# A change to a kernel

A Trainium2 kernel in raw Bass. Each change is traced through the code before it is run; then its result is given, and at the end why.

## The inputs

From the reference program:

~~~python
D_MODEL = 1024
BATCH = 1
SEQ = 256
DEPTH = 2
MEM_LEN = 256
N_BRANCHES = 4
MIX_WIDTH = D_MODEL // N_BRANCHES
HEAD_DIM = 64
MIX_HEADS = MIX_WIDTH // HEAD_DIM
NSA_CMP_LEN = 32
NSA_CMP_STRIDE = 16
NSA_SLC_LEN = 64
NSA_TOP_N = 8
NSA_WINDOW = 512
Q_BLOCK = 128
FORCE_BONUS = 1e4
N_BUCKETS = 32
MAX_DISTANCE = 128
RET_CHUNK = 128
ROPE_BASE = 10000.0
RET_NORM_EPS = 1e-5
RWKV_DECAY_LORA = 32
RWKV_AAA_LORA = 32
RWKV_GATE_LORA = 64
RWKV_GN_EPS = 64e-5
RWKV_SIZES = (MIX_WIDTH, MIX_WIDTH, MIX_WIDTH, RWKV_DECAY_LORA, RWKV_AAA_LORA, RWKV_GATE_LORA)
RWKV_COLS = sum(RWKV_SIZES)
CONV_WIDTH = 3
XA_HEADS = 4
XA_HEAD_DIM = D_MODEL // XA_HEADS
D_FF = 4 * D_MODEL
IN_SIZES = (MIX_WIDTH, 6 * HEAD_DIM, 3 * MIX_HEADS, 4 * MIX_WIDTH, RWKV_COLS, 3 * MIX_WIDTH, N_BRANCHES * D_MODEL)
IN_COLS = sum(IN_SIZES)
RMS_EPS = 1e-6
NEG_INF = -1e30
DEPTH_2 = 1
D_MIX = D_MODEL
SB_HEAD_DIM = 64
D_SB = D_MIX // 2
SB_HEADS = D_SB // SB_HEAD_DIM
BLOCK_Q = 128
LRU_BLOCKS = 4
def setup_inputs(seed=0):
    out = dict(first_inputs(seed))
    for name, value in second_inputs(seed + 1).items():
        if name != "x":
            out[name + "_2"] = value
    return out
def setup_inputs(seed=0):
    import zlib
    import numpy as np
    out = dict(_drawn_inputs(seed))
    spreads = {}
    factors = {'nsa_cmp_pe': 4.692,
     'ret_norm_g': 5.121,
     'rwkv_w2': 3.081,
     'rwkv_a0': 2.768,
     'rwkv_k_k': 5.525,
     'rwkv_k_a': 4.495,
     'rwkv_ln_g': 5.468,
     'rwkv_ln_b': 5.367,
     'ln_xa_pre': 2.763,
     'ln_xa_post': 2.814,
     'ln_mlp_pre': 2.766,
     'ln_mlp_post': 2.922,
     'q_norm_g_2': 8.0,
     'k_norm_g_2': 6.375,
     'lru_conv_b_2': 6.573,
     'lru_wa_2': 2.692,
     'lru_ba_2': 22.869,
     'lru_bx_2': 8.0,
     'conf_dw_b_2': 5.305,
     'conf_ln_g_2': 4.628,
     'conf_ln_b_2': 64.0,
     'conf_pw_b_2': 6.47,
     'norm2_g_2': 4.125}
    for name, (base, spread) in spreads.items():
        noise = np.random.default_rng([zlib.crc32(name.encode()), seed]).standard_normal(out[name].shape)
        drawn = base * np.exp(spread * noise) if base else spread * noise
        out[name] = jnp.asarray(drawn.astype(out[name].dtype))
    for name, factor in factors.items():
        out[name] = (out[name] * factor).astype(out[name].dtype)
    return out
~~~

## The kernel

This version passes the check below. Parts that the changes do not touch are left out, as marked.

~~~python
import collections
import itertools
import math
from contextlib import ExitStack
import numpy as np
import concourse.bass as bass
from concourse import mybir
F32 = mybir.dt.float32
FR = mybir.dt.float32r
ALU = mybir.AluOpType
ACT = mybir.ActivationFunctionType
AX = mybir.AxisListType
MUL, ADD, SUB, MAX = ALU.mult, ALU.add, ALU.subtract, ALU.max
# ... lines 14 to 18 left out
MORE = 2
# ... lines 20 to 23 left out
        self.at, self.n = {}, 0
# ... lines 25 to 67 left out
    half = 32
# ... lines 69 to 93 left out
    for nm, v in (("eps6", 1e-6), ("eps5", 1e-5), ("eps64", 64e-5), ("tiny", 1e-36)):
# ... lines 95 to 111 left out
def pieces():
    big, wide, half = [(8, 256)] * 2, [(4, 512)] * 2, [(2, 1024)] * 2
# ... lines 114 to 116 left out
        out += [big] * 8 + [half] * 2 + [wide] * 2 + [big] * 4 + [wide] * 4 + [big] + ([big, wide] * 7) + [wide]
    out += [big] * 3 + [wide] + [big] + [[(16, 128)] * 4] + [wide] * 2
# ... lines 119 to 124 stand in the diff
class Count:
    def __init__(self, sem):
        self.sem, self.n = sem, 0
        self.way, self.at = "both", {"both": {}, "few": {}, "many": {}}
    def __call__(self, *name):
        self.n += 1
        self.at[self.way][name] = self.n
        return 1
    def mark(self, *name):
        self.at[self.way][name] = self.n
# ... lines 135 to 137 left out
class Nothing:
    def then_inc(self, sem, n):
        return self
class Seq:
    def __init__(self, eng=None):
        self.e, self.seen = eng, {}
    def wait_ge(self, sem, value):
        if value > self.seen.get(sem.name, 0):
            self.seen[sem.name] = value
            if self.e is not None:
                self.e.wait_ge(sem, value)
# ... lines 149 to 178 left out
    def memset(self, o, v):
        return Nothing() if self.e is None else self.e.memset(o, v)
    def dma_start(self, o, a):
        return Nothing() if self.e is None else self.e.dma_start(o, a)
class Banks:
    def __init__(self):
        self.now = {"turn": list(range(8)), "had": {}}
    def take(self, name):
        b = self.now["turn"].pop(0)
# ... lines 188 to 193 stand in the diff
        return b, before
    def give(self, b):
        self.now["turn"].append(b)
# ... lines 197 to 200 left out
def build(nc, W, CW, CS, CO, PR, PR2, GB, x_in, mem_in, out, scratch, bias_d, gate_d):
    ctx = ExitStack()
    with ctx:
# ... lines 204 to 221 left out
        psum = ctx.enter_context(nc.psum_tensor("psum", [128, 8, 512], F32))
        def sem(name):
            return ctx.enter_context(nc.semaphore(name))
        s_pe, s_act, s_dve, s_pool = sem("tensor_done"), sem("scalar_done"), sem("vector_done"), sem("pool_done")
        s_const, s_par, s_x, s_once = sem("const_in"), sem("par_in"), sem("x_in"), sem("once_in")
        s_w = [sem(f"weights_in{n}") for n in range(RING + 2 * MORE)]
        s_hank, s_bias, s_cmp, s_rope, s_decay = (sem(n) for n in ("hankel", "bias_in", "cmp_in", "rope_in", "decay_in"))
        s_gate = [sem(f"gate_out{n}") for n in range(2)]
        s_gin = [sem(f"gate_in{n}") for n in range(4)]
        s_gain, s_post, s_mem, s_par2, s_out = (sem(n) for n in ("gain_in", "post_in", "mem_in", "par2_in", "out_done"))
        P, A, V, G = Count(s_pe), Count(s_act), Count(s_dve), Count(s_pool)
        engines = (P, A, V, G)
        banks = collections.defaultdict(int)
        freed = {}
        def C(name):
            o, n = SHAPE_COLS.at[name]
            return cst[:, o:o + n]
# ... lines 239 to 255 left out
        def half(b, q=None):
            v = psum[:, b, :].rearrange("p (q n) -> p q n", q=2)
            return v if q is None else v[:, q, :]
        def heads4(b):
# ... lines 260 to 265 stand in the diff
        def al(*dims, of=arena):
            n = int(np.prod(dims))
            o = ar["n"]
            ar["n"] += n
            assert ar["n"] <= ar["top"], (ar["n"], ar["top"])
            v = of[:, o:o + n]
            if len(dims) == 2:
                v = v.rearrange("p (a b) -> p a b", a=dims[0])
            if len(dims) == 3:
                v = v.rearrange("p (a b c) -> p a b c", a=dims[0], b=dims[1])
            return v
# ... lines 277 to 283 left out
        for l in range(2):
# ... lines 285 to 287 left out
            if l == 0:
                m0.bm = al(4, 384)
# ... lines 290 to 292 left out
            ar["n"] = ARENA - 2564
# ... lines 294 to 300 stand in the diff
            L.vg, L.gt, L.Xc = al(2, 140), al(2, 12), al(32, 47)
            L.ck, L.kcmp, L.VB = al(2, 64), al(16), al(4, 64)
            L.S = {(br, t): (al(4, 128 * (t + 1)), al(4, 4)) for br in (1, 2) for t in range(2)}
            L.BC, L.Sc, L.st, L.pcT = al(8, 15), al(8, 32), al(8, 4), al(2, 128)
            L.pT = {}
            for br in (1, 2):
# ... lines 307 to 339 left out
            L.tmp4, L.gth, L.cs = al(2, 256), al(2, 256), al(2, 256)
            L.dec, L.att, L.rk, L.rv = al(4, 384), al(4, 384), al(2, 256), al(2, 256)
# ... lines 342 to 347 stand in the diff
            L.Gt, L.mg, L.mt = al(32, 256), al(8, 256), al(8, 256)
# ... lines 349 to 361 left out
        b2 = Place()
        b2.n1 = norm_place()
        ar["n"] = 0
        b2.zx, b2.xg, b2.vv, b2.zu = al(2, 259), al(2, 256), al(2, 512), al(2, 286)
        b2.yc = [al(4, 256), b2.zx.rearrange("p a b -> p (a b)")[:, 0:512].rearrange("p (a b) -> p a b", a=2), al(2, 256)]
        b2.zq, b2.k, b2.rk, b2.qg = al(8, 256), al(4, 256), al(2, 2, 4), al(4)
        b2.never = al(384)
        b2.st = [[al(2, 384) for _ in range(2)] for _ in range(3)]
        b2.rec = [al(2, 256) for _ in range(5)] + [al(2, 8), al(4)]
        b2.cnf = [al(2, 256), al(2, 256), al(1, 256)]
        b2.q = [b2.rec[3], b2.rec[4]]
        b2.sq, b2.rb = b2.rec[1], b2.rec[2]
# ... lines 374 to 394 left out
        mo.mk, mo.posm, mo.flg = al(2, 32), al(2, 32), al(4)
# ... lines 396 to 404 left out
        mo.gp = al(2, 32, 2, of=rounded)
# ... lines 406 to 422 left out
        for way in ("few", "many"):
            times = [0] * len(slots)
            for u in range(n_units):
                n, had = slot_of(u)
                m = u - n_ring - RING
                if way == "few" and m >= MORE:
                    n = (m + RING) % len(slots)
                    n = n if n >= RING else (n_ring + n) % RING
                    had = u - len(slots) if m >= 2 * MORE else None
# ... lines 432 to 440 left out
        def before(u):
# ... lines 442 to 448 left out
        def parts(u):
            k, w = units[u]
            if P.way == "few" and u >= n_ring:
                hi, lo = uppers[(u - n_ring) % 6], lows[slot_at["few", u]]
            else:
                hi, lo = hls[u % 3][:, 0:2048], hls[u % 3][:, 2048:4096]
            return tuple(x[:, 0:k * w].rearrange("p (k n) -> p k n", k=k) for x in (hi, lo))
        def raw(u):
# ... lines 457 to 460 left out
        def tensor(pe, branch):
            turn = Banks()
            now = {"unit": 0}
            def bank(*name, keep=False):
                b, before = turn.keep(name) if keep else turn.take(name)
                if before in freed:
                    of, n = freed[before]
# ... lines 468 to 473 stand in the diff
                    ins = pe.matmul(o, a, b, start and i == 0, stop and i == n - 1, skip)
                return ins
            def mm3(o, ops, start=True, stop=True):
                n = len(ops)
                for i, ((ah, al_), (bh, bl)) in enumerate(ops):
# ... lines 479 to 482 left out
            def unit():
                u = now["unit"]
                now["unit"] = u + 1
                pe.wait_ge(s_dve, V["lo", u])
                return u, *parts(u)
            def proj(rhs, *name):
# ... lines 489 to 491 left out
                for q in range(n):
                    cs = slice(128 * q, 128 * q + 128)
# ... lines 494 to 522 left out
            def tok_out(lhs, *name, between=None, ready=None):
# ... lines 524 to 532 left out
                for i in range(2):
                    u, _, _ = unit()
                    if ready:
                        for kk in range(2):
                            pe.wait_ge(s_dve, V[ready[0], 2 * i + kk, ready[1]])
# ... lines 538 to 545 left out
                two = [unit()[0] for _ in range(2)]
# ... lines 547 to 563 left out
            def stats(src, *name):
                b = bank(*name)
                mm(psum[:, b, :], [(C("bones"), flat(src))]).then_inc(s_pe, P(*name))
# ... lines 567 to 577 left out
            for l in range(2):
# ... lines 579 to 586 left out
                if l == 0:
# ... lines 588 to 591 left out
                    for h in range(4):
                        b = bank("bias", h)
                        mm(psum[:, b, 0:384], [(C("rev"), m0.hank[:, h, :])]).then_inc(s_pe, P("bias", h))
# ... lines 595 to 606 left out
                pe.wait_ge(s_dve, V["Xc", l])
                mm(psum[0:47, b, 0:64], [(L.Xc[:, i, :], L.cw[:, i, :]) for i in range(32)]).then_inc(s_pe, P("cmp", l))
# ... lines 609 to 622 stand in the diff
                            b = bank("pT", br, t, kc, l)
                            pe.wait_ge(s_dve, V["p", br, t, l])
                            for h in range(4):
                                ins = pe.transpose(psum[:, b, 128 * h:128 * h + 128],
                                                   L.S[br, t][0][:, h, 128 * kc:128 * kc + 128], C("ident"))
                            ins.then_inc(s_pe, P("pT", br, t, kc, l))
                scores(1, L.ksT, "ksT")
                b = bank("ckT", l)
                pe.wait_ge(s_act, A["ck", l])
                pe.transpose(psum[:, b, 0:15], flat(L.ck[0:15]), C("ident")[0:15, 0:15]).then_inc(s_pe, P("ckT", l))
# ... lines 633 to 644 stand in the diff
                fill()
                b = bank("pcT", l)
                pe.wait_ge(s_dve, V["pc", l])
                for t in range(2):
                    ins = pe.transpose(psum[:, b, 128 * t:128 * t + 128], flat(L.Sc[:, 4 * t:4 * t + 4, :]), C("ident"))
# ... lines 650 to 672 left out
                for i in (0, 2):
                    b = bank("rot", i, l)
                    pe.wait_ge(s_act, A["raw", i, l])
                    mm(psum[:, b, :], [(C("rot"), flat(L.raw[:, i:i + 2, :]))]).then_inc(s_pe, P("rot", i, l))
# ... lines 677 to 687 stand in the diff
                for j in range(2):
                    b = bank("ro", j, l)
                    pe.wait_ge(s_dve, V["att", 3, l])
# ... lines 691 to 697 left out
                    ins.then_inc(s_pe, P("ro", j, l))
                warm(6)
                pe.wait_ge(s_act, A["ro", 1, l])
                stats(L.ro, "rmean", l)
                fill()
                pe.wait_ge(s_dve, V["rsq", l])
# ... lines 704 to 710 stand in the diff
                        for j in range(2):
# ... lines 712 to 725 stand in the diff
                    pe.wait_ge(s_dve, V["Am", 0, c, l])
                    for h in range(4):
                        ins = pe.transpose(psum[:, b, 128 * h:128 * h + 128], L.Am[c][:, h, :], C("ident"))
# ... lines 729 to 751 left out
                def r_of(c):
                    b = bank("R", c, l)
                    pe.wait_ge(s_act, A["tm", "v", l])
                    pe.wait_ge(s_dve, V["Mm" if c else "M", l])
# ... lines 756 to 808 left out
                for m in BRANCHES:
                    u, wh, wl = unit()
                    for jj in range(4):
                        b = bank("merge", m, jj, l)
                        pe.wait_ge(s_dve, V["oT", m, l])
                        for q in range(2):
                            cs = slice(256 * jj + 128 * q, 256 * jj + 128 * q + 128)
# ... lines 816 to 830 left out
                for t in range(2):
                    for hp in range(2):
# ... lines 833 to 838 left out
                        ins.then_inc(s_pe, P("sx", t, hp, l))
# ... lines 840 to 867 left out
                def down(g):
                    two = {}
# ... lines 870 to 892 left out
            def keys_var(i):
                b = bank("kvar", i)
                pe.wait_ge(s_dve, V["ksq", i])
                for t in range(2):
                    for j in range(2):
                        c = 4 * t + 2 * j
                        ins = mm(psum[:, b, c:c + 2], [(b2.cnf[1][:, j, 128 * t:128 * t + 128], C("bones")[:, 0:128:64])])
                ins.then_inc(s_pe, P("kvar", i))
# ... lines 901 to 911 stand in the diff
                for e in range(2):
                    b = bank("cum", hg, e)
                    mm(psum[:, b, 0:256], [(C("tri_ge"), lk[:, e, 0:256])], stop=False, skip=True)
                    mm(psum[:, b, 128:256], [(C("ones"), lk[:, e, 256:384])], start=False, skip=True)
                    mm(psum[:, b, 256:384], [(C("tri_ge"), lk[:, e, 256:384])]).then_inc(s_pe, P("cum", hg, e))
# ... lines 917 to 928 left out
            def group_norm(i, n, sqa):
                b = bank("gn", i)
                pe.wait_ge(s_dve, V["gnsq", i])
                mm(psum[:, b, 0:256], [(C("ones"), sqa[:, j, :]) for j in range(n)]).then_inc(s_pe, P("gn", i))
# ... lines 933 to 986 left out
            mm(psum[:, b, 0:256], [(C("ones"), cu[:, j, :]) for j in range(2)]).then_inc(s_pe, P("cmean"))
# ... lines 988 to 990 left out
            mm(psum[:, b, 0:256], [(C("ones"), ct1[:, j, :]) for j in range(2)]).then_inc(s_pe, P("cvar"))
# ... lines 992 to 1008 left out
            rt = R("rt").rearrange("p (k n) -> p k n", k=8)
# ... lines 1010 to 1016 left out
            pe.wait_ge(s_dve, V["mk"])
            mm(psum[:, b, 0:32], [(C("s_lt_t"), mo.mk[:, 0, :])])
            mm(psum[:, b, 32:64], [(C("ones"), mo.mk[:, 0, :]), (C("s_lt_t"), mo.mk[:, 1, :])])
            mm(psum[:, b, 64:96], [(C("ones"), mo.mk[:, 0, :]), (C("ones"), mo.mk[:, 1, :])]).then_inc(s_pe, P("counts"))
            def few():
# ... lines 1022 to 1057 left out
                def turn_(e):
# ... lines 1059 to 1063 left out
                    ins.then_inc(s_pe, P("turn", e))
# ... lines 1065 to 1119 left out
            def many():
                def expert_in(e):
                    for nm in ("dg", "du"):
                        two = [unit() for _ in range(2)]
                        for i in (0, 2):
                            b = bank(nm, e, i)
                            for q in range(2):
                                cs = slice(128 * (i + q), 128 * (i + q) + 128)
# ... lines 1128 to 1151 left out
        def scalar(ac, branch):
            now = {"unit": 0, "split": 0}
# ... lines 1154 to 1157 left out
            def copy(o, a, *name):
                act(o, a, ACT.Copy, *name)
            def gone(*name):
                freed[name] = (A, A.n)
# ... lines 1162 to 1166 left out
            def upper():
# ... lines 1168 to 1172 left out
                if before(v) >= 0:
                    ac.wait_ge(s_pe, P["unit", before(v)])
# ... lines 1175 to 1211 left out
            for l in range(2):
# ... lines 1213 to 1259 left out
                copy(L.ksT, half(banks["kcks", l], 1), "ksT", l)
# ... lines 1261 to 1270 stand in the diff
                copy(L.kwT, half(banks["kw", l], 0), "kwT", l)
# ... lines 1272 to 1285 left out
                def exps(br):
                    for t in range(2):
                        Sp, f = L.S[br, t]
                        for hp in range(2):
                            ac.wait_ge(s_dve, V["smax", br, t, hp, l])
                            for h in (2 * hp, 2 * hp + 1):
                                act(Sp[:, h, :], Sp[:, h, :], ACT.Exp, "sexp", br, t, l, bias=f[:, h, 1:2], acc=f[:, h, 2:3])
                def turn_p(br):
                    for t in range(2):
                        for kc in range(t + 1):
                            key = ("pT", br, t, kc, l)
                            ac.wait_ge(s_pe, P[key])
# ... lines 1298 to 1344 left out
                for j in range(2):
                    ac.wait_ge(s_pe, P["ro", j, l])
# ... lines 1347 to 1430 left out
                for t in range(2):
                    for hp in range(2):
                        i = 4 * t + 2 * hp
                        ac.wait_ge(s_dve, V["sxmax", t, hp, l])
# ... lines 1435 to 1438 left out
                def values(j):
                    for t in range(2):
                        key = ("vx", j, l, t)
                        ac.wait_ge(s_pe, P[key])
# ... lines 1443 to 1448 left out
                for mc in range(2):
                    for h in range(4):
                        key = ("pxT", mc, h, l)
                        ac.wait_ge(s_pe, P[key])
# ... lines 1453 to 1529 left out
            for i in (0, 2):
# ... lines 1531 to 1540 left out
                if i:
                    ac.wait_ge(s_dve, V["zq", 0])
# ... lines 1543 to 1630 left out
            def few():
# ... lines 1632 to 1636 left out
                def pair(b):
                    return flat(psum[:, b:b + 2, :])
# ... lines 1639 to 1648 left out
                def turn_(e):
                    ac.wait_ge(s_pe, P["turn", e])
# ... lines 1651 to 1709 left out
        def vector(ve, branch):
            now = {"unit": 0, "split": 0}
            def tt(o, a, b, op, *name, after=True):
                if after:
                    ve.wait_ge(s_dve, V.n)
                ve.tensor_tensor(o, a, b, op).then_inc(s_dve, V(*name))
# ... lines 1716 to 1719 left out
            def stt(o, a, s, b, op0, op1, *name, after=True):
                if after:
                    ve.wait_ge(s_dve, V.n)
                ve.scalar_tensor_tensor(o, a, s, b, op0, op1).then_inc(s_dve, V(*name))
            def copy(o, a, *name):
                ve.wait_ge(s_dve, V.n)
                ve.tensor_copy(o, a).then_inc(s_dve, V(*name))
# ... lines 1727 to 1732 left out
            def mset(o, v, *name):
                ve.wait_ge(s_dve, V.n)
                ve.memset(o, v).then_inc(s_dve, V(*name))
# ... lines 1736 to 1738 left out
            def gone(*name):
                freed[name] = (V, V.n)
# ... lines 1741 to 1747 left out
            def lower_part():
# ... lines 1749 to 1752 left out
                hi, lo = parts(v)
                ve.wait_ge(s_act, A["hi", v])
                tt(lo, raw(v), hi.bitcast(F32), SUB, "lo", v, after=False)
            def norm(src, n, t, *name):
                ve.wait_ge(s_act, A[(*name, "sq", t, 0)])
                ts(n.rs[:, 4 + t:5 + t], n.rs[:, 2 * t:2 * t + 1], 1.0 / 1024, 1e-6, MUL, ADD, *name, "ms", t)
                ve.wait_ge(s_act, A[(*name, "rt", t)])
# ... lines 1760 to 1765 left out
            def norm_cut(dst, t, *name, full=None):
                for j in range(2):
                    sl = (slice(None), slice(4 * j, 4 * j + 4), slice(128 * t, 128 * t + 128))
                    pv = heads4(banks[(*name, t, j)])
                    ve.wait_ge(s_act, A[(*name, "hi", t, j)])
# ... lines 1771 to 1774 left out
            def post(gb, n, rs, tmp, t, *name):
                ve.wait_ge(s_act, A[(*name, "sq", t, 0)])
                ts(rs[:, 4 + t:5 + t], rs[:, 2 * t:2 * t + 1], 1.0 / 1024, 1e-6, MUL, ADD, *name, "ms", t)
                ve.wait_ge(s_act, A[(*name, "rt", t)])
# ... lines 1779 to 1788 left out
            for l in range(2):
# ... lines 1790 to 1809 left out
                def fill(n=1):
                    for _ in range(n):
# ... lines 1812 to 1817 left out
                        elif kind == "u":
                            mset(L.u[:, :, 0:2], 0.0)
                            ve.wait_ge(s_pe, P["u", l])
                            ve.wait_ge(s_act, A["bc", 2, l])
                            tt(L.u[:, :, 2:258], half(banks["u", l]), L.bc[:, 2:4, :], MUL, "u", l)
# ... lines 1823 to 1829 stand in the diff
                ve.wait_ge(s_act, A["kcT", l])
                for e in range(2):
                    es = slice(64 * e, 64 * e + 64)
                    for q in range(2):
                        tt(L.Xc[es, 16 * q:16 * q + 16, 32 * e:32 * e + 15],
                           L.kcT[es, 16 * q:16 * q + 240].rearrange("p (n l) -> p l n", l=16),
# ... lines 1836 to 1842 left out
                def scores(br):
                    for t in range(2):
# ... lines 1845 to 1857 stand in the diff
                    for t in range(2):
                        Sp, f = L.S[br, t]
                        ve.wait_ge(s_act, A["sexp", br, t, l])
                        rec(f[:, :, 3:4], f[:, :, 2:3])
                        tt(f[:, :, 3:4], f[:, :, 3:4], gtv[:, t, :, br:br + 1], MUL)
                        tt(Sp, Sp, wide(f[:, :, 3:4], 128 * (t + 1)), MUL, "p", br, t, l)
                scores(1)
                fill()
                for t in range(2):
                    o = 31 + 128 * (1 - t)
                    copy(L.BC[:, 4 * t:4 * t + 4, :], L.bm[:, :, o:o + 16 * 14 + 1:16])
                mset(flat(L.Sc), 0.0)
                scores(2)
                shares(1)
# ... lines 1872 to 1879 stand in the diff
                red(st[:, :, 1:2], Sv, ADD)
                rec(st[:, :, 1:2], st[:, :, 1:2])
                for t in range(2):
                    ts4 = slice(4 * t, 4 * t + 4)
                    stt(st[:, ts4, 1:2], gtv[:, t, :, 0:1], C("rowf")[:, t:t + 1], st[:, ts4, 1:2], MUL, MUL)
                tt(Sv, Sv, wide(st[:, :, 1:2], 15), MUL, "pc", l)
                shares(2)
                fill(2)
                for j in range(2):
                    ve.wait_ge(s_act, A["onsa", j, l])
                    lower((oT[0][0][:, j, :], oT[0][1][:, j, :]), psum[:, banks["onsa", j, l], 0:256], "oT", 0, l)
# ... lines 1891 to 1897 stand in the diff
                    stt(L.zf[:, i, :], L.zf[:, i, :], R(f"mu{l}")[:, i:i + 1], L.zr[:, i, 1:257], MUL, ADD, "zf", l)
                for j in range(2):
                    ts(L.kk[:, j, :], L.k[:, j, :], R(f"k_k{l}")[:, j:j + 1], None, MUL, None)
                tt(L.t1, L.kk, L.kk, MUL, "kksq", l)
# ... lines 1902 to 1907 left out
                cos, sin = (L.cs[:, i:i + 1, :].broadcast_to([128, 2, 256]) for i in range(2))
                ve.wait_ge(s_rope, 16 * (l + 1))
                for i in (0, 2):
                    rw = L.raw[:, i:i + 2, :]
                    ve.wait_ge(s_pe, P["rot", i, l])
                    tt(L.tmp4, half(banks["rot", i, l]), sin, MUL)
# ... lines 1914 to 1922 stand in the diff
                ve.wait_ge(s_act, A["a2", l])
                ts(L.lw, L.lw, -ce, -ce, MUL, ADD)
                ts(L.aa, L.aa, 0.5, 0.5, MUL, ADD, after=False)
                for i in range(4):
                    scan(L.cl[:, i, :], C("ones"), L.lwc[:, i, :])
# ... lines 1928 to 1941 left out
                stt(L.kk, L.t2, 1e12, L.kk, ALU.min, MUL)
                ve.wait_ge(s_act, A["Em", l])
# ... lines 1944 to 1950 stand in the diff
                ve.wait_ge(s_pe, P["bonus", l])
# ... lines 1952 to 1954 left out
                stt(L.rcen, half(banks["rmean", l]), -1.0 / 64, L.ro, MUL, ADD)
# ... lines 1956 to 1958 left out
                f4 = "p j (c n) -> p (j c) n"
                ve.wait_ge(s_act, A["mid", l])
                tt(L.rP.rearrange(f4, c=2), L.r.rearrange(f4, c=2), L.Ep, MUL)
# ... lines 1962 to 1974 stand in the diff
                tt(L.rcen, L.rcen, L.gs, MUL)
                for j in range(2):
                    ts(L.rcen[:, j, :], L.rcen[:, j, :], R(f"ret_g{l}")[:, j:j + 1], 0.5, MUL, MUL, "rout", l)
# ... lines 1978 to 1996 stand in the diff
                    ve.wait_ge(s_pe, P["U", 0, c, l])
                    tt(L.T[c], heads4(banks["U", 0, c, l]), one, ADD, "T", 0, c, l)
# ... lines 1999 to 2006 stand in the diff
                    for c in range(2):
# ... lines 2008 to 2041 left out
                first = L.Gt[:, 8 * BRANCHES[0]:8 * BRANCHES[0] + 8, :]
# ... lines 2043 to 2074 left out
                for jj in range(4):
                    js = slice(2 * jj, 2 * jj + 2)
                    merge(BRANCHES[3], jj)
                    ve.wait_ge(s_pool, G["sum", BRANCHES[2], jj, l])
# ... lines 2079 to 2101 left out
                for t in range(2):
                    for hp in range(2):
                        i = 4 * t + 2 * hp
                        ve.wait_ge(s_pe, P["sx", t, hp, l])
# ... lines 2106 to 2154 left out
            lam = R("lam").unsqueeze(2)
            def logits(hg):
# ... lines 2157 to 2165 stand in the diff
                            "zs", hg)
                    gone("z", hg, e)
            def log_keep(hg):
                zs, lk = b2.st[hg % 3]
                ve.wait_ge(s_act, A["keep", hg])
                stt(lk, zs, 0.0, lk, MAX, ADD, "lk", hg)
# ... lines 2172 to 2178 left out
            def group_norm(i, n, rn):
# ... lines 2180 to 2182 left out
                for j in range(n):
                    stt(b2.yc[i][:, j, :], b2.yc[i][:, j, :], R("og")[:, q + j:q + j + 1], rn[:, 0, :], MUL, MUL, "gnout", i)
            def group_lower(i, n):
# ... lines 2186 to 2192 stand in the diff
            stt(b2.qg[:, 0:1], R("qg"), 0.125, R("kg"), MUL, MUL)
            mset(b2.zx[:, :, 0:3], 0.0)
            mset(b2.zu[:, :, 0:30], 0.0)
# ... lines 2196 to 2198 left out
            for i in (0, 2):
# ... lines 2200 to 2204 left out
                if i:
                    ve.wait_ge(s_pe, P["kvar", 0])
# ... lines 2207 to 2215 stand in the diff
            unit()
            ve.wait_ge(s_act, A["cgt"])
            stt(b2.zu[:, :, 30:286], ct1, 1.0, cu, ADD, MUL)
# ... lines 2219 to 2307 left out
            for t in range(2):
                for j in range(2):
                    ve.wait_ge(s_act, A["n2", "hi", t, j])
# ... lines 2311 to 2353 left out
            def few():
# ... lines 2355 to 2367 left out
                def turn_(e):
# ... lines 2369 to 2372 left out
                    hi, lo = (mo.aT[e % 2][:, :, s, :] for s in range(2))
# ... lines 2374 to 2429 left out
        def pool(gp, branch):
            def gain(name):
                i = gain_of[name]
                gp.dma_start(gn[:, 0:1024], GB[rows[i]:rows[i] + 1, :].broadcast_to([128, 1024])).then_inc(s_gain, 16)
            def post(dst, i):
                gp.dma_start(dst[:, 0:1024], GB[i:i + 1, :].broadcast_to([128, 1024])).then_inc(s_post, 16)
            def gates(l, *ns):
                for n in ns:
# ... lines 2438 to 2442 left out
                    gp.dma_start(gate_d[:, 512 * g:512 * g + 512], flat(layers[l].stg[n % 2])).then_inc(s_gate[n % 2], 16)
            def gates_back(l, n):
# ... lines 2445 to 2447 left out
                gp.dma_start(flat(layers[l].Gt[:, 8 * m:8 * m + 8, :]), gate_d[:, 2048 * m:2048 * m + 2048]).then_inc(s_gin[m], 16)
# ... lines 2449 to 2453 left out
            for l in range(2):
# ... lines 2455 to 2457 left out
                if l == 0:
                    gp.wait_ge(s_dve, V["bias"])
                    gp.dma_start(bias_d, m0.bm).then_inc(s_bias, 16)
# ... lines 2461 to 2463 left out
                gp.dma_start(L.bm, bias_d).then_inc(s_hank, 16)
                gp.dma_start(flat(L.cw), CW[l]).then_inc(s_cmp, 16)
                gp.wait_ge(s_pe, P["nsa end", l])
                gp.wait_ge(s_act, A["onsa", 1, l])
# ... lines 2468 to 2477 stand in the diff
                    gates_back(l, n)
                gates(l, 14, 15)
# ... lines 2480 to 2484 left out
                first = L.Gt[:, 8 * BRANCHES[0]:8 * BRANCHES[0] + 8, :]
                for m in BRANCHES[1:3]:
                    for jj in range(4):
                        js = slice(2 * jj, 2 * jj + 2)
                        gp.wait_ge(s_dve, V["merge", m, jj, l])
                        gp.wait_ge(s_pool, G.n)
                        gp.tensor_tensor(first[:, js, :], first[:, js, :], L.Gt[:, 8 * m + 2 * jj:8 * m + 2 * jj + 2, :],
                                         ADD).then_inc(s_pool, G("sum", m, jj, l))
# ... lines 2493 to 2502 left out
                gp.wait_ge(s_act, A["mlp", l, "hi", 1, 1])
# ... lines 2504 to 2514 left out
        def sync(sp, branch):
            def load(u):
                k, w = units[u]
                n, had = slot_at[way(), u], slot_had[way(), u]
                if had is not None and (whole(had) or P.way == "few" and had >= n_ring):
                    sp.wait_ge(s_pe, P["unit", had])
                elif had is not None:
                    sp.wait_ge(s_dve, V["lo", had])
# ... lines 2523 to 2588 left out
def pack_params(i):
# ... lines 2590 to 2600 left out
        for nm, src in (("ret_g", "ret_norm_g"), ("w0", "rwkv_w0"), ("a0", "rwkv_a0"), ("k_k", "rwkv_k_k"),
                        ("k_a", "rwkv_k_a"), ("r_k", "rwkv_r_k"), ("ln_g", "rwkv_ln_g"), ("ln_b", "rwkv_ln_b")):
# ... lines 2603 to 2610 left out
    for nm, src in (("wa", "lru_wa_2"), ("wx", "lru_wx_2")):
# ... lines 2612 to 2625 left out
    rt = np.concatenate([i["router_coarse_2"][0], i["router_fine_2"][0]], 1)
# ... lines 2627 to 2685 left out
def kernel(**inputs):
# ... lines 2687 to 2689 left out
    cs, co = shape_constants()
# ... lines 2691 to 2705 left out
~~~

## The check

Each version is built for the chip and then run in the instruction-level simulator with its race detector on. The run must end, and the outputs must be finite and agree with the reference within bounds. A version can fail by a data race, a semaphore race, a deadlock, NaN or inf, wrong values, a read of memory that it has not written, or a refusal by the build. The simulator fills memory that was never written with NaN and refuses most reads of bytes that still belong to an earlier tile. The race detector takes semaphore waits and drains, with what follows from them, as order. Queue order serves between TensorE's matmuls and transposes, except in the row-tile case below; on another engine it does not order a compute instruction's write after an earlier compute instruction's read, whatever the distance. It also counts as data races, when nothing orders them, two engines on one PSUM bank and 32-partition quadrant, reads included; two matmuls from different row tiles of one tiling mode into one bank and quadrant; and two Pool instructions in which different Q7 cores both read or both write the same 16 partitions, the cores being counted from each operand's start partition. A wait on an engine's compute instruction covers its earlier compute instructions. Most reads of SBUF or PSUM bytes last written under another tensor's name are refused, padding included.

## Change 1, to the kernel above

~~~diff
--- before.py
+++ after.py
@@ -119,6 +119,7 @@
     out += [wide] * 2 + [wide, wide, wide] * 31 + [wide]
     return out
 BRANCHES = (0, 1, 3, 2)
+M_PAIRS = ((("ab", 0), ("ab", 1)), (("ak", 0), ("rb", 0)), (("rk", 0), ("rk", 1)), (("ak", 1), ("rb", 1)))
 def fill_list():
     return ([("zr", i) for i in (0, 2, 4, 6)] + [("raw", 0), ("raw", 2), ("g",), ("v",)]
             + [("bc", 0), ("bc", 2), ("u",)] + [("gate", n) for n in range(16)])
@@ -188,6 +189,16 @@
         self.now["turn"].append(b)
         before, self.now["had"][b] = self.now["had"].get(b), name
         return b, before
+    def two(self, *names):
+        turn = self.now["turn"]
+        first = next(b for b in turn if b ^ 1 in turn)
+        out = []
+        for b, name in zip((first & ~1, first | 1), names):
+            turn.remove(b)
+            turn.append(b)
+            out.append((b, self.now["had"].get(b)))
+            self.now["had"][b] = name
+        return out
     def keep(self, name):
         b, before = self.take(name)
         self.now["turn"].remove(b)
@@ -260,6 +271,12 @@
             return psum[:, b, :].rearrange("p (h n) -> p h n", h=4)
         def flat(ap):
             return ap.rearrange("p a b -> p (a b)")
+        def across(two):
+            return psum[:, two[0]:two[0] + 2, :]
+        def rows_of(e):
+            return slice(64 * e, 64 * e + 64)
+        def by_row(ap):
+            return ap.rearrange("p (j e) n -> p e j n", e=2)
         def again(ap, c):
             return flat(ap)[:, 512 * c:512 * c + 512].rearrange("p (h n) -> p h n", h=4)
         ar = {"n": 0, "top": ARENA}
@@ -294,7 +311,7 @@
             L.bc, L.u = al(4, 256), al(2, 258)
             L.stg = [al(2, 256) for _ in range(2)]
             ar["n"] = lower
-            L.qz, L.bm = al(4, 256), al(4, 384)
+            L.q2, L.bm = al(4, 256)[:, 0:2, :], al(4, 384)
             spare, n = al(3072), 0
             L.cw = spare[:, 0:2048].rearrange("p (a b) -> p a b", a=32)
             L.kcT, L.ksT, L.kwT = al(256), al(256), al(256)
@@ -342,6 +359,7 @@
             L.raw, L.rq, L.gs = al(4, 256), al(4, 256), al(2, 256)
             L.mid = al(4, 8)
             assert ar["n"] <= above
+            L.rq2 = L.rq[:, 0:2, :]
             L.ro, L.rcen, L.rsqb, L.rrb = L.raw[:, 0:2, :], L.raw[:, 2:4, :], L.rq[:, 0:2, :], L.rq[:, 2:4, :]
             L.midv = L.mid.rearrange("p (j c) n -> p j c n", c=2)
             ar["n"] = 0
@@ -468,6 +486,13 @@
                     pe.wait_ge(of.sem, n)
                 banks[name] = b
                 return b
+            def pair(*name):
+                for e, (b, before) in enumerate(turn.two((*name, 0), (*name, 1))):
+                    if before in freed:
+                        of, n = freed[before]
+                        pe.wait_ge(of.sem, n)
+                    banks[(*name, e)] = b
+                return banks[(*name, 0)], banks[(*name, 1)]
             def mm(o, pairs, start=True, stop=True, skip=False):
                 n = len(pairs)
                 for i, (a, b) in enumerate(pairs):
@@ -609,14 +634,15 @@
                 def scores(br, kT, key):
                     for t in range(2):
                         nk = 128 * (t + 1)
-                        for hp in range(2):
-                            b = bank("s", br, t, hp, l)
-                            pe.wait_ge(s_act, A["qz", l])
-                            pe.wait_ge(s_act, A[key, l])
+                        two = pair("s", br, t, l)
+                        pe.wait_ge(s_act, A["q2", l])
+                        pe.wait_ge(s_act, A[key, l])
+                        for j in range(2):
                             for e in range(2):
-                                ins = mm(psum[:, b, 256 * e:256 * e + nk],
-                                         [(L.qz[:, 2 * hp + e, 128 * t:128 * t + 128], kT[:, 0:nk])])
-                            ins.then_inc(s_pe, P("s", br, t, hp, l))
+                                es = rows_of(e)
+                                ins = mm(psum[:, two[e], 256 * j:256 * j + nk],
+                                         [(L.q2[es, j, 128 * t:128 * t + 128], kT[es, 0:nk])])
+                        ins.then_inc(s_pe, P("s", br, t, l))
                 def turn_p(br):
                     for t in range(2):
                         for kc in range(t + 1):
@@ -633,12 +659,14 @@
                 fill()
                 scores(2, L.kwT, "kwT")
                 fill()
-                b = bank("sc", l)
+                two = pair("sc", l)
                 pe.wait_ge(s_act, A["kcmp", l])
                 for t in range(2):
-                    for h in range(4):
-                        c = 32 * (4 * t + h)
-                        ins = mm(psum[:, b, c:c + 15], [(L.qz[:, h, 128 * t:128 * t + 128], L.kcmp[:, 0:15])])
+                    for j in range(2):
+                        for e in range(2):
+                            es = rows_of(e)
+                            c = 32 * (2 * t + j)
+                            ins = mm(psum[:, two[e], c:c + 15], [(L.q2[es, j, 128 * t:128 * t + 128], L.kcmp[es, 0:15])])
                 ins.then_inc(s_pe, P("sc", l))
                 fill()
                 turn_p(1)
@@ -677,11 +705,14 @@
                 pe.wait_ge(s_dve, V["kksq", l])
                 stats(L.t1, "kknorm", l)
                 fill()
-                for h in range(4):
-                    b = bank("att", h, l)
+                for j in range(2):
+                    two = [bank("att", 2 * j + e, l) for e in range(2)]
                     pe.wait_ge(s_dve, V["rk", l])
-                    mm(psum[:, b, 0:256], [(L.rk[:, h // 2, 0:128], L.rq[:, h, :])])
-                    mm(psum[:, b, 256:384], [(L.rk[:, h // 2, 128:256], L.rq[:, h, 128:256])]).then_inc(s_pe, P("att", h, l))
+                    for c, o in ((0, slice(0, 256)), (128, slice(256, 384))):
+                        for e in range(2):
+                            es = rows_of(e)
+                            ins = mm(psum[:, two[e], o], [(L.rk[es, j, c:c + 128], L.rq2[es, j, c:256])])
+                    ins.then_inc(s_pe, P("att", j, l))
                 pe.wait_ge(s_dve, V["rkr", l])
                 stats(L.t1, "bonus", l)
                 fill()
@@ -704,7 +735,7 @@
                 stats(L.rsqb, "rvar", l)
                 fill()
                 fill()
-                pe.wait_ge(s_dve, V["aPz", l])
+                pe.wait_ge(s_dve, V["aP", l])
                 for nm, src in (("v", L.v), ("b", L.bP), ("k", L.kP)):
                     b = bank("tm", nm, l)
                     for c in range(2):
@@ -712,14 +743,18 @@
                             ins = pe.transpose(psum[:, b, 256 * c + 128 * j:256 * c + 128 * j + 128],
                                                src[:, j, 128 * c:128 * c + 128], C("ident"))
                     ins.then_inc(s_pe, P("tm", nm, l))
-                for nm, c in (("ab", 0), ("ab", 1), ("ak", 0), ("rb", 0), ("rk", 0), ("ak", 1), ("rb", 1), ("rk", 1)):
-                    lt = L.bP if nm[1] == "b" else L.kP
-                    rt = L.aPz if nm[0] == "a" else L.rPz
-                    b = bank("M", nm, c, l)
-                    for h in range(4):
-                        ins = mm(psum[:, b, 128 * h:128 * h + 128],
-                                 [(lt[:, h // 2, 128 * c:128 * c + 128], rt[:, h, 128 * c:128 * c + 128])])
-                    ins.then_inc(s_pe, P("M", nm, c, l))
+                for n, both in enumerate(M_PAIRS):
+                    two = pair("M", n, l)
+                    for i, (nm, c) in enumerate(both):
+                        lt = L.bP if nm[1] == "b" else L.kP
+                        rt = L.aP if nm[0] == "a" else L.rP
+                        cs = slice(128 * c, 128 * c + 128)
+                        for j in range(2):
+                            o = slice(256 * i + 128 * j, 256 * i + 128 * j + 128)
+                            for e in range(2):
+                                es = rows_of(e)
+                                ins = mm(psum[:, two[e], o], [(lt[es, j, cs], rt[es, j, cs])])
+                    ins.then_inc(s_pe, P("M", n, l))
                 fill()
                 for c in range(2):
                     b = bank("U", 0, c, l)
@@ -901,11 +936,12 @@
             def scores(hg):
                 pe.wait_ge(s_dve, V["zq", hg // 2])
                 pe.wait_ge(s_act, A["bk", 2 * (hg // 2)])
-                for e in range(2):
-                    h = 2 * hg + e
-                    b = bank("z", hg, e)
-                    mm(psum[:, b, 0:256], [(b2.k[:, hg, 0:128], b2.zq[:, h, :])])
-                    mm(psum[:, b, 256:384], [(b2.k[:, hg, 128:256], b2.zq[:, h, 128:256])]).then_inc(s_pe, P("z", hg, e))
+                two = [bank("z", hg, e) for e in range(2)]
+                for c, o in ((0, slice(0, 256)), (128, slice(256, 384))):
+                    for e in range(2):
+                        es = rows_of(e)
+                        ins = mm(psum[:, two[e], o], [(b2.k[es, hg, c:c + 128], b2.zq[es, hg, c:256])])
+                ins.then_inc(s_pe, P("z", hg))
             def sums(hg):
                 lk = b2.st[hg % 3][1]
                 pe.wait_ge(s_dve, V["lk", hg])
@@ -1261,10 +1297,7 @@
                 gone("kcks", l)
                 unit()
                 ac.wait_ge(s_pe, P["q", l])
-                ac.wait_ge(s_dve, V["qz0", l])
-                for h in range(4):
-                    e = 64 * (h % 2)
-                    copy(L.qz[e:e + 64, h, :], half(banks["q", l], h // 2)[e:e + 64, :], "qz", l)
+                copy(L.q2, half(banks["q", l]), "q2", l)
                 gone("q", l)
                 unit()
                 ac.wait_ge(s_pe, P["kw", l])
@@ -1823,7 +1856,6 @@
                             gone("u", l)
                 mset(flat(L.Xc), 0.0)
                 mset(L.zr[:, :, 0:1], 0.0)
-                mset(flat(L.qz), 0.0, "qz0", l)
                 unit()
                 unit()
                 pe_ = R(f"pe{l}")
@@ -1845,13 +1877,16 @@
                         nk = 128 * (t + 1)
                         Sp, f = L.S[br, t]
                         mo_ = 128 * (1 - t)
+                        two = tuple(banks["s", br, t, l, e] for e in range(2))
+                        ve.wait_ge(s_pe, P["s", br, t, l])
                         for hp in range(2):
                             hs = slice(2 * hp, 2 * hp + 2)
-                            ve.wait_ge(s_pe, P["s", br, t, hp, l])
                             ve.wait_ge(s_hank, 48 + 16 * l)
-                            stt(Sp[:, hs, :], half(banks["s", br, t, hp, l])[:, :, 0:nk], 0.125, L.bm[:, hs, mo_:mo_ + nk],
+                            stt(Sp[:, hs, :], across(two)[:, :, 256 * hp:256 * hp + nk], 0.125, L.bm[:, hs, mo_:mo_ + nk],
                                 MUL, ADD)
-                            gone("s", br, t, hp, l)
+                            if hp:
+                                for e in range(2):
+                                    gone("s", br, t, l, e)
                             red(f[:, hs, 0:1], Sp[:, hs, :], MAX)
                             ts(f[:, hs, 1:2], f[:, hs, 0:1], -1.0, None, MUL, None, "smax", br, t, hp, l)
                 def shares(br):
@@ -1872,8 +1907,11 @@
                 fill()
                 Sv, st = L.Sc[:, :, 0:15], L.st
                 ve.wait_ge(s_pe, P["sc", l])
-                stt(Sv, psum[:, banks["sc", l], 0:256].rearrange("p (a n) -> p a n", n=32)[:, :, 0:15], 0.125, L.BC, MUL, ADD)
-                gone("sc", l)
+                two = tuple(banks["sc", l, e] for e in range(2))
+                for e in range(2):
+                    stt(by_row(Sv)[:, e], psum[:, two[e], 0:128].rearrange("p (a n) -> p a n", n=32)[:, :, 0:15], 0.125,
+                        by_row(L.BC)[:, e], MUL, ADD)
+                    gone("sc", l, e)
                 red(st[:, :, 0:1], Sv, MAX)
                 tt(Sv, Sv, wide(st[:, :, 0:1], 15), SUB, "scmax", l)
                 ve.wait_ge(s_act, A["scexp", l])
@@ -1891,7 +1929,6 @@
                     gone("onsa", j, l)
                 V.mark("nsa end", l)
                 fill()
-                mset(flat(L.rq), 0.0)
                 ve.wait_ge(s_act, A["zr", 6, l])
                 tt(L.zf, L.zr[:, :, 0:256], L.zr[:, :, 1:257], SUB)
                 for i in (6, 2, 3, 0, 1, 4, 5):
@@ -1914,9 +1951,7 @@
                     gone("rot", i, l)
                     tt(rw, rw, cos, MUL)
                     if i == 0:
-                        for h in range(4):
-                            es = slice(64 * (h % 2), 64 * (h % 2) + 64)
-                            tt(L.rq[es, h, :], L.raw[es, h // 2, :], L.tmp4[es, h // 2, :], ADD)
+                        tt(L.rq2, rw, L.tmp4, ADD)
                     else:
                         tt(L.rk, rw, L.tmp4, ADD, "rk", l)
                 ce = 0.5 * math.exp(-0.5)
@@ -1944,7 +1979,7 @@
                 tt(L.cl, L.cl, L.lwc, SUB, "clq", l)
                 ve.wait_ge(s_decay, 16 * (l + 1))
                 for h in range(4):
-                    ve.wait_ge(s_pe, P["att", h, l])
+                    ve.wait_ge(s_pe, P["att", h // 2, l])
                     tt(L.att[:, h, :], psum[:, banks["att", h, l], 0:384], L.dec[:, h, :], MUL, "att", h, l, after=False)
                     gone("att", h, l)
                 fill()
@@ -1962,13 +1997,7 @@
                 tt(L.t1, L.kk, L.aa, MUL)
                 tt(L.bP.rearrange(f4, c=2), L.t1.rearrange(f4, c=2), L.Em, MUL)
                 tt(L.kP.rearrange(f4, c=2), L.k2.rearrange(f4, c=2), L.Em, MUL)
-                stt(L.aP.rearrange(f4, c=2), L.kk.rearrange(f4, c=2), -1.0, L.Eq, MUL, MUL)
-                ve.wait_ge(s_pool, G["aPz0", l])
-                ve.wait_ge(s_dve, V.n)
-                for h in range(4):
-                    es = slice(64 * (h % 2), 64 * (h % 2) + 64)
-                    copy(L.aPz[es, h, :], L.aP[es, h // 2, :])
-                    copy(L.rPz[es, h, :], L.rP[es, h // 2, :], "aPz", l)
+                stt(L.aP.rearrange(f4, c=2), L.kk.rearrange(f4, c=2), -1.0, L.Eq, MUL, MUL, "aP", l)
                 fill()
                 ve.wait_ge(s_act, A["rvar", l])
                 tt(L.rcen, L.rcen, L.rrb, MUL)
@@ -1978,19 +2007,24 @@
                 fill()
                 ve.wait_ge(s_act, A["oT1", l])
                 lower(oT[1], L.rcen, "oT", 1, l)
-                def masked(nm, c):
-                    mk = C("s_lt_t" if nm[0] == "a" else "s_le_t").unsqueeze(1).broadcast_to([128, 4, 128])
-                    ve.wait_ge(s_pe, P["M", nm, c, l])
-                    tt(L.M[nm, c], heads4(banks["M", nm, c, l]), mk, MUL, "M", l)
-                    gone("M", nm, c, l)
+                def masked(n, i):
+                    nm, c = M_PAIRS[n][i]
+                    mk = C("s_lt_t" if nm[0] == "a" else "s_le_t").unsqueeze(1).unsqueeze(1).broadcast_to([128, 2, 2, 128])
+                    two = tuple(banks["M", n, l, e] for e in range(2))
+                    ve.wait_ge(s_pe, P["M", n, l])
+                    tt(by_row(L.M[nm, c]), across(two)[:, :, 256 * i:256 * i + 256].rearrange("p e (j n) -> p e j n", j=2),
+                       mk, MUL, "M", l)
+                    if i:
+                        for e in range(2):
+                            gone("M", n, l, e)
                 def level(i, c):
                     lev = C("lev")[:, 128 * i:128 * i + 128].unsqueeze(1).broadcast_to([128, 4, 128])
                     tt(L.Am[c], L.M["ab", c], lev, MUL, "Am", i, c, l)
                 for c in range(2):
-                    masked("ab", c)
+                    masked(0, c)
                     level(0, c)
-                for nm in ("ak", "rb", "rk"):
-                    masked(nm, 0)
+                for i in range(2):
+                    masked(1, i)
                 fill()
                 one = C("ident").unsqueeze(1).broadcast_to([128, 4, 128])
                 for c in range(2):
@@ -1999,8 +2033,9 @@
                     gone("U", 0, c, l)
                     tt(L.TT[c], L.Am[c], one, ADD, "TT", 0, c, l)
                     level(1, c)
-                for nm in ("ak", "rb", "rk"):
-                    masked(nm, 1)
+                for n in (2, 3):
+                    for i in range(2):
+                        masked(n, i)
                 fill()
                 for i in range(1, 7):
                     fill()
@@ -2157,9 +2192,9 @@
                 zs = b2.st[hg % 3][0]
                 if hg >= 3:
                     ve.wait_ge(s_pe, P["ya", hg - 3])
+                ve.wait_ge(s_pe, P["z", hg])
                 for e in range(2):
                     b = banks["z", hg, e]
-                    ve.wait_ge(s_pe, P["z", hg, e])
                     for t, c0, c1 in ((0, 0, 256), (1, 256, 384)):
                         c = 2 * (hg % 2) + e
                         stt(zs[:, e, c0:c1], psum[:, b, c0:c1], b2.rk[:, hg // 2, t, c:c + 1], b2.never[:, c0:c1], MUL, ADD,
@@ -2186,7 +2221,6 @@
                 q = (0, 4, 6)[i]
                 ve.wait_ge(s_act, A["ynorm", i])
                 lower(tuple(x[:, q:q + n, :] for x in axv), b2.yc[i], "ynorm", i)
-            mset(flat(b2.zq), 0.0)
             for o in (0, 256):
                 ts(b2.never[:, o:o + 128], C("s_lt_t"), -1.0, 1e30, ADD, MUL)
             mset(b2.never[:, 128:256], 0.0)
@@ -2207,9 +2241,7 @@
                 tt(ct1, b2.k[:, i:i + 2, :], b2.k[:, i:i + 2, :], MUL, "ksq", i)
                 ve.wait_ge(s_act, A["qvar", i])
                 rec(b2.rb, b2.rb)
-                for e in range(2):
-                    es = slice(64 * e, 64 * e + 64)
-                    stt(b2.zq[es, 2 * i + e:2 * i + 4:2, :], b2.q[i // 2][es], b2.qg[es, 0:1], b2.rb[es], MUL, MUL, "zq", i // 2)
+                stt(b2.zq[:, i:i + 2, :], b2.q[i // 2], b2.qg[:, 0:1], b2.rb, MUL, MUL, "zq", i // 2)
             unit()
             ve.wait_ge(s_act, A["rk", 2])
             rec(b2.rk, b2.rk)
@@ -2468,10 +2500,6 @@
                 gp.wait_ge(s_dve, V["nsa end", l])
                 gp.dma_start(L.cs, CO[:, 2432:2944].rearrange("p (h n) -> p h n", h=2)).then_inc(s_rope, 16)
                 gp.dma_start(L.dec, CO[:, 896:896 + 1536].rearrange("p (h n) -> p h n", h=4)).then_inc(s_decay, 16)
-                gp.wait_ge(s_pe, P["ro", 1, l])
-                gp.wait_ge(s_dve, V["att", 3, l])
-                gp.memset(flat(L.aPz), 0.0).then_inc(s_pool, G("aPz"))
-                gp.memset(flat(L.rPz), 0.0).then_inc(s_pool, G("aPz0", l))
                 gates(l, *range(14))
                 gp.wait_ge(s_pe, P["y", 1, l])
                 for n in range(3):
~~~

### Trace

1. Hunks in order.
- `M_PAIRS`: four pairs of (matrix, chunk).
- `Banks.two`: takes an even/odd bank pair.
- `across`, `rows_of`, `by_row`: view helpers.
- `L.q2` is the first half of the old `qz` space; `L.rq2` is `L.rq[:, 0:2, :]`.
- `pair` in `tensor`.
- `scores`, `sc`, `att`, `M`, `z` on TensorE: zero-padded K=128 becomes K=64 at partitions 0 and 64; semaphore names become `("s",br,t,l)`, `("att",j,l)`, `("M",n,l)`, `("z",hg)`.
- Scalar: four `qz` copies become one `q2` copy; the `qz0` wait goes.
- Vector: memsets of `qz`, `rq`, `zq` go; the readers of `s`, `sc`, `M`, `z` change; `rq2`, `aP`, `zq` are written without padding.
- Pool: two waits and the `aPz`/`rPz` memsets go.

2. `two`. With turn `[3,4,5,6,7,0,1,2]`, `first` is 3, since 2 is present; the loop takes 2 and then 3, giving `[4,5,6,7,0,1,2,3]`. The even bank gets the first name. Each bank returns its own previous occupant, and `pair` waits on each one in `freed`. Bank 2, the most recent, can be reused at once, but only after that wait. Release names: `gone("s", br, t, l, e)`, `gone("sc", l, e)` and `gone("M", n, l, e)` match `(*name, e)`. No reuse is missed.

3. Can the shorter reuse distance deadlock? For M with no bank kept, the four pairs use four different even/odd pairs, eight banks, as the old eight takes did. Recent occupants include `tm` banks, which another engine empties after `P("tm", ...)`, already issued, and fill banks. Vector calls `fill()` twice between `aP` and `masked(0, ...)`. For s: the occupants before `scores(2)` include scores(1), released by vector straight after its first wait. PE issues `s 2` and `sc` before `turn_p(1)`. A cycle would arise, for one, if a fill's bank that PE needs here were released after `P["pT", 1, ...]` on scalar. Scalar's fill positions are left out, so no cycle can be shown.

4. Row tiles. Do two row tiles ever write one bank? In `scores`, e=0 writes `two[0]` and e=1 writes `two[1]`, for j=0 at columns 0 and for j=1 at 256. In `sc` the columns are `32 * (2*t + j)`, at most 96 to 111. M uses `256*i + 128*j`, last 384 to 512, exactly the 512 of a bank. `att` and `z` take two separate banks. In every case row tile e stays in bank e. The Trainium skill's PSUM page puts the row-tile collision in one bank and quadrant; it is absent here. Each output has its own start, and nothing accumulates across starts, so clearing written bits costs nothing.

5. Completion. Each group increments on its last matmul, the e=1 one. Does it cover e=0? The Trainium skill's TensorE page says concurrent matmuls finish in program order and one increment on the last is sound; the check also has a wait cover earlier instructions. Covered.

6. Values of s. Head h=2j+e lies in rows 64e of `q2[:, j]`; the old copy put `half(banks["q", l], h // 2)[e:e + 64]` there. The old full-K product with one nonzero half used the same 64 rows of kT, so both halves already hold what odd and even heads need. The reader `across(two)[:, :, 256*hp:256*hp+nk]` has shape [128,2,nk], with middle index e, into `Sp[:, 2hp:2hp+2]`. For t=1, hp=1: columns 256 to 512 of both banks, heads 2 and 3. `gone` comes after the hp=1 `stt`, which is the last read.

7. Values of sc. Row 4t+2j+e of Sc is `by_row(Sv)[:, e]` index 2t+j; the PSUM view has a=2t+j. `L.BC` has the same 4t+h order. Both banks are read under one wait.

8. att: `L.rk[es, j, c:c+128]` against `rq2[es, j, c:256]`, 256 columns and then 128 into 256:384. Vector waits `P["att", h // 2, l]` and reads bank `("att", h, l)`; h=3 uses j=1. `tt(L.rq2, rw, L.tmp4, ADD)` has three [128,2,256] operands and precedes the `rk` write, and PE waits `V["rk", l]`, which covers it.

9. M. PE waits `V["aP", l]`, the last of rP, bP, kP, aP, so all four are written. The mask is [128,1,1,128] broadcast to [128,2,2,128]; PSUM input [128,2,2,128]; output `by_row` with steps 128, 256, 1. Three free dims on each operand fit the three 3-D patterns of the tensor_tensor layout. Only one tensor input is PSUM. Run: n=1 masks ak0 and rb0; n=2 masks rk0 and rk1; n=3 masks ak1 and rb1. All eight are done. Does rk0, now later, miss a reader? `V["M", l]` names the last mask, and `r_of(0)` waits on that. Banks release at i=1, after the second read. Could rk1's write now land on an input still read by pair 3? The addresses of `L.M` are not printed; nothing shows an overlap.

10. Removed `qz0` wait on scalar. Its own subject, the memset, is gone. Did it also order q2's bytes after older users? Scalar's `ksT` copy into the neighbouring `spare` came earlier with no `qz0` wait, and the `q2` copy still waits `P["q", l]`, whose projection waited on vector's `lo` and hence on vector's earlier work. The older tenants of these bytes are in left-out lines.

11. Removed Pool lines. The waits on `ro 1` and `att 3` guarded the memsets over old tenants. What follows is `gates`, reading `stg` into DRAM, with its own lines partly left out; `gates_back` stays behind `P["y", 1, l]`. `G.n` is a running count, so with fewer increments each Pool value and the waits on it shift alike. `aPz` has no printed reader left.

12. z. i=0 writes `zq[:, 0:2]` and i=2 writes `zq[:, 2:4]`; hg reads index hg, and rows 64e give head 2hg+e, as before. The old h=5 (hg=2, e=1) came from `q[1]` row half 1, j=0; the same now. `P["z", hg]` is waited once before both e. No `z` matmul reads indices 4 to 7.

13. rq memset: removed with its padding. Indices 2:4 are `rrb`, and `rvar` from scalar precedes its read. PE's read of rq2 precedes `ro`, `rmean` and `rvar` in its queue, so later writes to `rsqb` keep their order.

14. Weighing. No printed line shows a fault. The riskiest new access is the two-bank PSUM read by `across(two)`; it is closed by the single `ve.wait_ge(s_pe, P["s", br, t, l])` or `P["M", n, l]` and the per-bank `gone`. What remains open is a bank-order deadlock through unseen fills, and unseen aliases. The forecast is a pass.

Verdict before the run: it passes the check (chance of passing: 77 in 100).

### Result

The version passed the check. It also gave the right result on a Trainium2 chip.

## Why change 1 passed

A near version was refused by the build:

~~~text
AssertionError: scalar_tensor_tensor: in0 lowers to [[4096, 128], [512, 2], [32, 4], [1, 15]], which has 3 free dimensions of more than one element; the compiler back end takes at most two besides the partition dimension (contiguous dimensions merge: slice or rearrange the operand so that they do, or issue one scalar_tensor_tensor per outer index) (the compiler back end: "ScalarTensorTensor instruction requires 2D or 3D inputs")
  line 2602, in _: vector(Seq(eng), fork)
  line 1899, in vector: stt(by_row(Sv), across(two)[:, :, 0:128].rearrange("p e (a n) -> p e a n", n=32)[:, :, :, 0:15], 0.125,
  line 1744, in stt: ve.scalar_tensor_tensor(o, a, s, b, op0, op1).then_inc(s_dve, V(*name))
[cut]
~~~

From that version to this one:

~~~diff
--- before.py
+++ after.py
@@ -190,4 +190,14 @@
         before, self.now["had"][b] = self.now["had"].get(b), name
         return b, before
+    def two(self, *names):
+        turn = self.now["turn"]
+        first = next(b for b in turn if b ^ 1 in turn)
+        out = []
+        for b, name in zip((first & ~1, first | 1), names):
+            turn.remove(b)
+            turn.append(b)
+            out.append((b, self.now["had"].get(b)))
+            self.now["had"][b] = name
+        return out
     def keep(self, name):
         b, before = self.take(name)
@@ -263,6 +273,5 @@
             return ap.rearrange("p a b -> p (a b)")
         def across(two):
-            lo, hi = two
-            return psum[:, lo:hi + 1:hi - lo, :]
+            return psum[:, two[0]:two[0] + 2, :]
         def rows_of(e):
             return slice(64 * e, 64 * e + 64)
@@ -479,7 +488,10 @@
                 return b
             def pair(*name):
-                lo, hi = sorted(bank(*name, e) for e in range(2))
-                banks[(*name, 0)], banks[(*name, 1)] = lo, hi
-                return lo, hi
+                for e, (b, before) in enumerate(turn.two((*name, 0), (*name, 1))):
+                    if before in freed:
+                        of, n = freed[before]
+                        pe.wait_ge(of.sem, n)
+                    banks[(*name, e)] = b
+                return banks[(*name, 0)], banks[(*name, 1)]
             def mm(o, pairs, start=True, stop=True, skip=False):
                 n = len(pairs)
@@ -1897,7 +1909,7 @@
                 ve.wait_ge(s_pe, P["sc", l])
                 two = tuple(banks["sc", l, e] for e in range(2))
-                stt(by_row(Sv), across(two)[:, :, 0:128].rearrange("p e (a n) -> p e a n", n=32)[:, :, :, 0:15], 0.125,
-                    by_row(L.BC), MUL, ADD)
                 for e in range(2):
+                    stt(by_row(Sv)[:, e], psum[:, two[e], 0:128].rearrange("p (a n) -> p a n", n=32)[:, :, 0:15], 0.125,
+                        by_row(L.BC)[:, e], MUL, ADD)
                     gone("sc", l, e)
                 red(st[:, :, 0:1], Sv, MAX)
~~~

It holds because every score reader stays within the free dimensions its instruction allows. The tightest place is the compressed score. Splitting heads by row half spreads them over two banks, so one instruction would need the dimensions bank, a and n.

The near version did that: `stt(by_row(Sv), across(two)[:, :, 0:128].rearrange("p e (a n) -> p e a n", n=32)[:, :, :, 0:15], 0.125,`. The message lowers `in0` to `[[4096, 128], [512, 2], [32, 4], [1, 15]]`. A step of 32 over runs of 15 cannot merge, nor can a step of 512 over 4 times 32, so three free dimensions remain where `scalar_tensor_tensor` takes at most two. That rule comes from the message.

This version loops `for e in range(2)` and reads `psum[:, two[e], 0:128]` with `[:, :, 0:15]`: 4 by 15, two free dimensions. `by_row(Sv)[:, e]` and `by_row(L.BC)[:, e]` have two as well.

The `s` scores read `across(two)[:, :, 256 * hp:256 * hp + nk]`, 2 by nk, also two. `masked` writes `by_row(L.M[nm, c])` with steps 128, 256 and 1, three dimensions, but through `tt`, a `tensor_tensor`; the build accepted it.

For the row tiles, `two[e]` keeps each in its own bank, so the collision on the PSUM page is absent. The near version's refusal says nothing about its bank pairing by `sorted`: the build used that pairing, but the version was never simulated.

The trace in hindsight. The forecast was right. Steps 4 to 6 carry it: one bank per row tile, one increment on the last matmul, heads matched to rows. Step 7 checked the order of the `sc` rows and the wait, and never counted that instruction's free dimensions, where the near version was refused; step 9 counted them only for `tensor_tensor`. Step 3 is false in "released by vector straight after its first wait": `gone` comes after the hp=1 `stt`, behind the `s_hank` wait and the hp=0 `red` and `ts`. Step 10 is false in placing `ksT` in `spare`: `L.kcT, L.ksT, L.kwT = al(256), al(256), al(256)` allocates it after `spare`. Step 14 named the `across(two)` read as riskiest and gave waits, not operand shape. Steps 3, 9, 10 and 11 left fills and older tenants to left-out lines; the pass settles these doubts for the simulator, and the chip run gave right values.

To carry over. When a layout change spreads one PSUM read over two banks, count the free dimensions of each operand after contiguous ones merge, per instruction: `scalar_tensor_tensor` takes at most two. Check as well that row tiles of one tiling mode do not write one bank and quadrant, unless a wait or an explicit drain orders them.
